# A change to a kernel

A Trainium2 kernel in Tile. Each change is traced through the code before it is run; then its result is given, and at the end why.

## The inputs

From the reference program:

~~~python
D_MODEL = 1024
BATCH = 1
SEQ = 1024
DEPTH = 2
N_META = 16
N_EVEN = (DEPTH + 1) // 2
N_ODD = DEPTH // 2
LRU_WIDTH = D_MODEL // 2
LRU_HEADS = 4
LRU_HEAD_DIM = LRU_WIDTH // LRU_HEADS
CONV_WIDTH = 4
LRU_C = 8.0
MLA_HEADS = 8
MLA_NOPE = 64
MLA_ROPE = 32
MLA_V = 64
MLA_Q_RANK = D_MODEL // 4
MLA_KV_RANK = D_MODEL // 8
ATTN_BLOCK = 128
EVEN_IN = 2 * LRU_WIDTH + MLA_Q_RANK + MLA_KV_RANK + MLA_ROPE
EVEN_MIX = LRU_WIDTH + MLA_HEADS * MLA_V
RET_HEADS = 4
RET_QK_DIM = D_MODEL // RET_HEADS
RET_V_DIM = 2 * RET_QK_DIM
RET_CHUNK = 128
RET_IN = 2 * RET_HEADS * RET_QK_DIM + 2 * RET_HEADS * RET_V_DIM
RET_MIX = RET_HEADS * RET_V_DIM
D_FF = 4 * D_MODEL
ROPE_BASE = 10000.0
DN_ALPHA = (2 * DEPTH) ** 0.25
DN_BETA = (8 * DEPTH) ** -0.25
EPS = 1e-5
NEG_INF = -1e30
kernel_name = 'hybrid_rglru_mla_retention_deepnorm'
_drawn_inputs = setup_inputs
def setup_inputs(seed: int = 0) -> dict:
    key = jax.random.key(seed)
    ks = iter(jax.random.split(key, 40))
    f32 = jnp.float32
    def nrm(shape, scale):
        return jax.random.normal(next(ks), shape, f32) * scale
    u = jax.random.uniform(next(ks), (N_EVEN, LRU_WIDTH), f32, minval=0.9, maxval=0.999)
    a_base = u ** (1.0 / LRU_C)
    lru_lambda = jnp.log(a_base) - jnp.log1p(-a_base)
    return {
        'x': nrm((BATCH, SEQ, D_MODEL), 1.0),
        'meta_tokens': nrm((N_META, D_MODEL), 1.0),
        'ev_w_in': nrm((N_EVEN, D_MODEL, EVEN_IN), D_MODEL ** -0.5),
        'ev_conv_w': nrm((N_EVEN, CONV_WIDTH, LRU_WIDTH), CONV_WIDTH ** -0.5),
        'ev_conv_b': nrm((N_EVEN, LRU_WIDTH), 0.02),
        'ev_w_rg_a': nrm((N_EVEN, LRU_HEADS, LRU_HEAD_DIM, LRU_HEAD_DIM), LRU_HEAD_DIM ** -0.5),
        'ev_b_rg_a': nrm((N_EVEN, LRU_WIDTH), 0.02),
        'ev_w_rg_x': nrm((N_EVEN, LRU_HEADS, LRU_HEAD_DIM, LRU_HEAD_DIM), LRU_HEAD_DIM ** -0.5),
        'ev_b_rg_x': nrm((N_EVEN, LRU_WIDTH), 0.02),
        'ev_lru_lambda': lru_lambda,
        'ev_q_norm_g': 1.0 + nrm((N_EVEN, MLA_Q_RANK), 0.02),
        'ev_w_uq': nrm((N_EVEN, MLA_Q_RANK, MLA_HEADS * (MLA_NOPE + MLA_ROPE)), MLA_Q_RANK ** -0.5),
        'ev_kv_norm_g': 1.0 + nrm((N_EVEN, MLA_KV_RANK), 0.02),
        'ev_w_ukv': nrm((N_EVEN, MLA_KV_RANK, MLA_HEADS * (MLA_NOPE + MLA_V)), MLA_KV_RANK ** -0.5),
        'ev_w_out': nrm((N_EVEN, EVEN_MIX, D_MODEL), DN_BETA * EVEN_MIX ** -0.5),
        'od_w_in': nrm((N_ODD, D_MODEL, RET_IN), D_MODEL ** -0.5),
        'od_w_out': nrm((N_ODD, RET_MIX, D_MODEL), DN_BETA * RET_MIX ** -0.5),
        'ln_mix_g': 1.0 + nrm((DEPTH, D_MODEL), 0.02),
        'ln_mix_b': nrm((DEPTH, D_MODEL), 0.02),
        'mlp_w1': nrm((DEPTH, D_MODEL, D_FF), D_MODEL ** -0.5),
        'mlp_w2': nrm((DEPTH, D_FF, D_MODEL), DN_BETA * D_FF ** -0.5),
        'ln_mlp_g': 1.0 + nrm((DEPTH, D_MODEL), 0.02),
        'ln_mlp_b': nrm((DEPTH, D_MODEL), 0.02),
    }
def setup_inputs(seed=0):
    import zlib
    import numpy as np
    out = dict(_drawn_inputs(seed))
    spreads = {}
    factors = {'ev_conv_b': 23.232,
     'ev_b_rg_a': 200.0,
     'ev_b_rg_x': 200.0,
     'ev_q_norm_g': 8.0,
     'ev_kv_norm_g': 8.0,
     'ev_w_rg_a': 30.456,
     'ev_lru_lambda': 23.488,
     'ev_conv_w': 8.0,
     'ev_w_rg_x': 8.0}
    for name, (base, spread) in spreads.items():
        noise = np.random.default_rng([zlib.crc32(name.encode()), seed]).standard_normal(out[name].shape)
        drawn = base * np.exp(spread * noise) if base else spread * noise
        out[name] = __import__('jax').numpy.asarray(drawn.astype(out[name].dtype))
    for name, factor in factors.items():
        out[name] = (out[name] * factor).astype(out[name].dtype)
    return out
~~~

## The kernel

This version passes the check below. Parts that the changes do not touch are left out, as marked.

~~~python
import math
from collections import deque
import numpy as np
import concourse.bass as bass
import concourse.tile as tile
from concourse import mybir
F32 = mybir.dt.float32
F32R = mybir.dt.float32r
AF = mybir.ActivationFunctionType
ALU = mybir.AluOpType
AX = mybir.AxisListType
P = 128
D = 1024
KT = D // P
META = 16
SEQ = 1024
T = META + SEQ
LRU = 512
HEADS = 8
RET = 4
FF = 4096
NB = FF // 512
ALPHA = 4.0 ** 0.25
EPS = 1e-5
SCALE = 96.0 ** -0.5
SLOT = T
NSLOT = 50
SPANS = [(0, 348), (348, 694), (694, 1040)]
HALVES = [(0, 512), (512, 1024)]
CHUNKS = [(0, 272), (272, 528), (528, 784), (784, 1040)]
CHUNKS_X = [(0, 256), (256, 512), (512, 768), (768, 1024)]
ATOK = [(128 * i, min(128 * i + 128, T)) for i in range(9)]
PARAMS = [
    ("cw", 16), ("cb", 4), ("ba", 4), ("bx", 4), ("lam", 4), ("qg", 2), ("kg", 1),
    ("g00", 8), ("b00", 8), ("g01", 8), ("b01", 8), ("g10", 8), ("b10", 8), ("g11", 8), ("b11", 8),
]
CONSTS = [("ident", 128), ("ones", 128), ("amask", 128), ("rmask", 128), ("ks", 36), ("eps", 1)]
def _offsets(fields):
    at, out = 0, {}
    for name, n in fields:
        out[name] = (at, n)
        at += n
    return out, at
def _mtiles(w):
    k, m = w.shape
    return np.ascontiguousarray(
        w.reshape(k // P, P, m // P, P).transpose(2, 1, 0, 3).reshape(m // P, P, k))
def _cols(v):
    return v.reshape(-1, P).T
def _rope_tables(half):
    inv = (10000.0 ** (-np.arange(half, dtype=np.float32) / np.float32(half)).astype(np.float64)).astype(np.float32)
    ang = (np.arange(T, dtype=np.float32)[:, None] * inv[None, :]).astype(np.float64)
    return np.cos(ang).astype(np.float32).T, np.sin(ang).astype(np.float32).T
def _shape_constants():
# ... lines 55 to 57 left out
    def put(name, v):
        a, n = off[name]
        c[:, a:a + n] = v
    idx = np.arange(P)
    put("ident", np.eye(P, dtype=np.float32))
    put("ones", 1.0 / D)
    put("amask", np.where(idx[None, :] <= idx[:, None], 0.0, -1e30))
    put("rmask", np.where(idx[None, :] >= idx[:, None], 1.0, 0.0))
    put("eps", EPS)
    lg = np.log((1.0 - 2.0 ** (-5.0 - np.arange(RET))).astype(np.float32)).astype(np.float64)
    ks = np.zeros((P, RET, 9))
    for j, (a, b) in enumerate(ATOK):
        ks[:b - a, :, j] = np.exp(-lg[None, :] * np.arange(a, b)[:, None]) / 16.0
    put("ks", ks.reshape(P, 36))
    out["consts"] = c
    co, si = _rope_tables(16)
    out["rope32"] = np.stack([np.tile(np.concatenate([co, co]), (4, 1)),
                              np.tile(np.concatenate([-si, si]), (4, 1))])
    co, si = _rope_tables(128)
    out["ropek"] = np.stack([co, si])
    g = np.exp(lg[:, None] * np.arange(META, T)[None, :])
    q = np.stack([co[:, META:], si[:, META:]]).astype(np.float64)
    out["ropeq"] = (q[None] * g[:, None, None, :]).astype(np.float32)
    return {k: np.ascontiguousarray(v, np.float32) for k, v in out.items()}
def _lay_out(inp):
    a = {}
    h = np.concatenate([inp["meta_tokens"], inp["x"][0]], axis=0)
    a["xT"] = h.reshape(T, KT, P).transpose(1, 2, 0)
    w = inp["ev_w_in"][0]
    a["win"] = _mtiles(w[:, :1408])
# ... lines 88 to 116 left out
    return {k: np.ascontiguousarray(v) for k, v in a.items()}
class _Slot:
    def __init__(self, t, i):
        self.t, self.i = t, i
    def __getitem__(self, key):
        return self.t[key]
    @property
    def f(self):
        return self.t.bitcast(F32)
class _Trunk:
    def __init__(self, tc, d, out, scratch, spill):
        self.tc, self.nc, self.d, self.out, self.scratch, self.spill = tc, tc.nc, d, out, scratch, spill
        self.n = 0
    def run(self):
        tc = self.tc
        with tc.tile_pool(name="const", bufs=1) as cp, tc.tile_pool(name="slots", bufs=1) as sp, \
                tc.tile_pool(name="psum", bufs=1, space=bass.MemoryType.PSUM) as pp:
            self.cp, self.sp, self.pp = cp, sp, pp
            self.free = deque(range(NSLOT))
            self.rr = {}
            self.plan()
            self.constants()
            x = self.load_x()
            y, acc = self.even_mixer(x)
            x, acc = self.mlp(0, y, acc, T, SPANS, CHUNKS, keep=False)
            x, acc = self.odd_mixer(x)
            self.mlp(1, x, acc, SEQ, HALVES, CHUNKS_X, keep=False, last=True)
    def name(self, s):
        self.n += 1
        return f"{s}_{self.n}"
    def slot(self, dt=F32, shape=(P, SLOT), rows=P):
        i = self.free.popleft()
        return _Slot(self.sp.tile(list(shape), dt, name=self.name("s"), tag=f"u{i}"), i)
    def drop(self, *slots):
        for s in slots:
            self.free.append(s.i)
    def bank(self, cls):
        i = self.rr.get(cls, 0)
        self.rr[cls] = i + 1
        tag = {"a": ("s0", "s1"), "b": ("s2", "s3"), "t": ("t0", "t1"),
               "all": ("s0", "s1", "s2", "s3")}[cls]
        tag = tag[i % len(tag)]
        shape = [P, 2, 512] if tag[0] == "t" else [P, 512]
        return self.pp.tile(shape, F32, name=self.name("p"), tag=tag)
    def plan(self):
        d = self.d
        u = []
        u += [d["win"][m] for m in (8, 9, 10)] + [d["wkpe"]]
        u += [d["win"][m] for m in (4, 5, 6, 7, 0)] + [d["wrg"]]
        u += [d["win"][m] for m in (1, 2, 3)] + [d["wuqp"], d["wuqn"], d["wukv"]]
        u += [d["wout0"][m] for m in range(8)]
        def mlp(l):
            w1 = [[d[f"w1_{l}"][4 * b + i] for i in range(4)] for b in range(NB)]
            w2 = [[d[f"w2_{l}"][4 * b + i] for i in range(4)] for b in range(NB)]
            o = list(w1[0])
            for b in range(NB):
                if b + 1 < NB:
                    o += w1[b + 1]
                o += w2[b]
            return o
        u += mlp(0)
        for h in range(RET):
            u += [d["wv1"][4 * h + i] for i in range(4)]
            u += [d["wk1"][2 * h + i] for i in range(2)]
            u += [d["wq1"][2 * h + i] for i in range(2)]
            u += [d["wg1"][4 * h + i] for i in range(4)]
        u += [d["wo1a"][m] for m in range(8)]
        u += [d["wo1b"][m] for m in range(8)]
        u += mlp(1)
        self.units = u
        self.raw, self.ready = {}, {}
        self.n_raw = self.n_ready = self.n_used = 0
    def _load(self):
        i = self.n_raw
        src = self.units[i]
        s = self.slot(F32, (P, 1024))
        n = src.shape[-1]
        self.nc.sync.dma_start(s[:, :n], src)
        self.raw[i] = (s, n)
        self.n_raw += 1
    def _split(self):
        i = self.n_ready
        s, n = self.raw.pop(i)
        hi, lo = self.slot(F32R, (P, 1024)), self.slot(F32R, (P, 1024))
        self.round(hi[:, :n], s[:, :n])
        self.nc.vector.tensor_sub(lo[:, :n], s[:, :n], hi.f[:, :n])
        self.drop(s)
        self.ready[i] = (hi, lo)
        self.n_ready += 1
    def round(self, out, in_):
        self.nc.scalar.copy(out, in_)
    def ahead(self, reserve, splits=3, raws=2):
        end = len(self.units)
        while self.n_ready < min(end, self.n_used + splits):
            need = 2 + (1 if self.n_raw <= self.n_ready else 0)
            if len(self.free) < need + reserve:
                break
            if self.n_raw <= self.n_ready:
                self._load()
            self._split()
        while self.n_raw < min(end, self.n_ready + raws) and len(self.free) > reserve:
            self._load()
    def weight(self, reserve=4, splits=2, raws=2):
        i = self.n_used
        if self.n_raw <= i:
            self._load()
        if self.n_ready <= i:
            self._split()
        self.n_used += 1
        self.ahead(reserve, splits, raws)
        return self.ready.pop(i)
    def mm3(self, ps, pairs):
        n = len(pairs)
        for i, ((wh, wl), (xh, xl)) in enumerate(pairs):
            self.nc.tensor.matmul(ps, wh, xh, start=(i == 0), stop=False)
            self.nc.tensor.matmul(ps, wh, xl, start=False, stop=False)
            self.nc.tensor.matmul(ps, wl, xh, start=False, stop=(i == n - 1))
    def gemm(self, ps, w, x, lo, hi, kts=None, k0=0):
        kts = range(len(x)) if kts is None else kts
        self.mm3(ps, [((w[0][:, (k0 + k) * P:(k0 + k + 1) * P], w[1][:, (k0 + k) * P:(k0 + k + 1) * P]),
                       (x[k][0][:, lo:hi], x[k][1][:, lo:hi])) for k in kts])
    def split(self, src, hi, lo, hif, lo_eng=None):
        self.round(hi, src)
        (lo_eng or self.nc.vector).tensor_sub(lo, src, hif)
    def constants(self):
        nc, d = self.nc, self.d
        for key, fields in (("params", PARAMS), ("consts", CONSTS)):
            off, n = _offsets(fields)
            t = self.cp.tile([P, n], F32, name=key)
            nc.gpsimd.dma_start(t, d[key])
            for name, (a, w) in off.items():
                setattr(self, name, t[:, a:a + w])
    def load_x(self):
# ... lines 250 to 252 left out
        for k in range(KT):
            raw, hi, lo = self.slot(), self.slot(F32R), self.slot(F32R)
            (nc.sync if k % 2 else nc.scalar).dma_start(raw[:, :], self.d["xT"][k])
            if k == 1:
                self._split()
# ... lines 258 to 265 left out
    def rstd(self, ps, scale, y, t, v):
        nc = self.nc
        nc.scalar.activation(y, ps, AF.Abs_reciprocal_sqrt, scale=scale, bias=self.eps)
        nc.vector.tensor_scalar(v, ps, -0.5 * scale, -0.5 * EPS, ALU.mult, ALU.add)
        nc.vector.tensor_mul(t, y, y)
        nc.vector.tensor_mul(t, t, v)
        nc.vector.scalar_tensor_tensor(y, t, 1.5, y, ALU.add, ALU.mult)
        return y
    def layer_norm(self, acc, lo, hi, g, b, x, keep, out=None):
        nc = self.nc
        w = hi - lo
        cols = slice(lo, hi)
        tmp, tmp2 = self.slot(), self.slot()
        s1 = tmp[:, 0:w]
# ... lines 280 to 284 left out
        nc.tensor.matmul(mean, self.ones, s1, start=True, stop=True)
# ... lines 286 to 312 left out
    def rows_of(self, x, func=AF.Copy, reserve=6):
        nc = self.nc
        w = self.weight(reserve=reserve)
        t = self.slot()
        for lo, hi in SPANS:
            ps = self.bank("all")[:, :hi - lo]
            self.gemm(ps, w, x, lo, hi)
            nc.scalar.activation(t[:, lo:hi], ps, func)
        self.drop(*w)
        return t
    def rope_tables(self):
        cs, sn = self.slot(), self.slot()
        self.nc.sync.dma_start(cs[:, :], self.d["rope32"][0])
        self.nc.sync.dma_start(sn[:, :], self.d["rope32"][1])
        return cs, sn
    def even_mixer(self, x):
# ... lines 329 to 333 left out
        kp, kph, kpl = self.slot(), self.slot(F32R), self.slot(F32R)
        for lo, hi in SPANS:
# ... lines 336 to 346 left out
        kn = self.latents(lat[2:], self.kg, 8.0)
# ... lines 348 to 386 left out
        for m in range(4):
# ... lines 388 to 393 left out
            nc.vector.tensor_tensor_scan(u[:, :], a[:, :], i[:, :], 0.0, ALU.mult, ALU.add)
            nc.gpsimd.tensor_mul(gate[m][:, :], gate[m][:, :], u[:, :])
            nc.sync.dma_start(self.spill[m], gate[m][:, :])
            self.drop(u, r, a, i, gate[m])
        y = self.attention(q, kn[0], kph, kpl)
        self.ahead(reserve=20)
        out = []
        for m in range(4):
            t = self.slot()
            nc.sync.dma_start(t[:, :], self.spill[m])
            h, l = self.slot(F32R), self.slot(F32R)
            self.split(t[:, :], h[:, :], l[:, :], h.f)
            self.drop(t)
            out.append((h, l))
        return self.out_proj(out + y)
    def softplus8(self):
        nc = self.nc
        t = self.cp.tile([P, 28], F32, name="sp")
        e, s, q, r, m, a, b = (t[:, 4 * i:4 * i + 4] for i in range(7))
        nc.scalar.activation(e, self.lam, AF.Abs)
        nc.scalar.activation(e, e, AF.Exp, scale=-1.0)
        nc.vector.tensor_scalar(s, e, 2.0, None, ALU.add)
        nc.vector.reciprocal(s, s)
        nc.vector.tensor_mul(s, s, e)
        nc.vector.tensor_mul(q, s, s)
        nc.vector.memset(r, 1.0 / 17)
        for n in (15, 13, 11, 9, 7, 5, 3, 1):
            nc.vector.tensor_mul(r, r, q)
            nc.vector.tensor_scalar(r, r, 1.0 / n, None, ALU.add)
        nc.vector.tensor_mul(r, r, s)
        nc.vector.tensor_scalar(m, self.lam, -1.0, 0.0, ALU.mult, ALU.max)
        nc.vector.tensor_scalar(r, r, 2.0, None, ALU.mult)
        nc.vector.tensor_add(m, m, r)
        nc.vector.tensor_scalar(a, m, 8.0, None, ALU.mult)
        nc.vector.tensor_scalar(b, m, -8.0, None, ALU.mult)
        return a, b
    def latents(self, lat, g, scale):
# ... lines 431 to 437 left out
        for lo, hi in SPANS:
            ps = self.bank("all")[:, :hi - lo]
            nc.tensor.matmul(ps, self.ones, s[:, lo:hi], start=True, stop=True)
            r = self.rstd(ps, scale, u[:, 0:hi - lo], u[:, 348:348 + hi - lo], s[:, lo:hi])
            for i, t in enumerate(lat):
                nc.vector.scalar_tensor_tensor(t[:, lo:hi], t[:, lo:hi], g[:, i:i + 1], r, ALU.mult, ALU.mult)
                h, l = out[i]
# ... lines 445 to 447 left out
    def queries(self, qn):
# ... lines 449 to 452 left out
        for j in range(2):
            f, h, l = self.slot(), self.slot(F32R), self.slot(F32R)
            for lo, hi in SPANS:
                t = self.bank("t")
                for n in range(2):
                    ps = t[:, n, :hi - lo]
# ... lines 459 to 462 left out
            nc.vector.tensor_add(f[:, :], f[:, :], h.f)
            nc.scalar.copy(h[:, :], f[:, :])
            nc.vector.tensor_sub(l[:, :], f[:, :], h.f)
            self.drop(f)
            pe.append((h, l))
        self.drop(*w, cs, sn)
        w = self.weight(reserve=12, splits=1, raws=0)
        q = []
        for g in range(4):
            ab = [(self.slot(F32R), self.slot(F32R)) for _ in range(2)]
            for lo, hi in SPANS:
                ps = self.bank("all")[:, :hi - lo]
                self.mm3(ps, [((w[0][:, 512 * k + 128 * g:][:, :P], w[1][:, 512 * k + 128 * g:][:, :P]),
                               (qn[k][0][:, lo:hi], qn[k][1][:, lo:hi])) for k in range(2)])
                self.nope(ps, ab, lo, hi)
            for e in range(2):
                j = (2 * g + e) % 4
                for n in range(2):
                    nc.gpsimd.dma_start(ab[e][n][64:96, :], pe[g // 2][n][32 * j:32 * j + 32, :])
            q += ab
        self.drop(*w)
        for t in pe + qn:
            self.drop(*t)
        return q
    def keys(self, kn, w, g, kph, kpl):
        ab = [(self.slot(F32R), self.slot(F32R)) for _ in range(2)]
        for e in range(2):
            for n, t in enumerate((kph, kpl)):
                self.nc.gpsimd.dma_start(ab[e][n][64:96, :], t[64:96, :])
        for lo, hi in SPANS:
            ps = self.bank("a")[:, :hi - lo]
            self.mm3(ps, [((w[0][:, 128 * g:128 * g + P], w[1][:, 128 * g:128 * g + P]),
                           (kn[0][:, lo:hi], kn[1][:, lo:hi]))])
            self.nope(ps, ab, lo, hi)
        return ab
    def attention(self, q, kn, kph, kpl):
        w = self.weight(reserve=50)
        ks, vs, y, todo = {}, {}, [], []
        ks[0] = self.keys(kn, w, 0, kph, kpl)
        vs[0] = self.values(kn, w, 0)
        for g in range(4):
            down, up = list(range(8, -1, -1)), list(range(9))
            for a, b in zip(down, up):
                todo += [(g, 0, a), (g, 1, b)]
        n = len(todo)
        p, pt, ops, left = {}, {}, {}, {}
        for g in range(4):
            for e in range(2):
                left[g, e] = [4, 4, 1]
        for t in range(-3, n):
            if 0 <= t + 3 < n:
                g, e, i = todo[t + 3]
                if g % 2 == 0 and g // 2 not in vs:
                    vs[g // 2] = self.values(kn, w, g // 2)
                if g not in ks:
                    ks[g] = self.keys(kn, w, g, kph, kpl)
                p[t + 3] = self.softmax(q[2 * g + e], ks[g][e], i)
            if 0 <= t + 1 < n:
                g, e, i = todo[t + 1]
                pt[t + 1] = self.turn(p.pop(t + 1), i)
            if t < 0:
                continue
            g, e, i = todo[t]
            if e == 0 and i == 8:
                y.append((self.slot(F32R), self.slot(F32R)))
            c = i // 4
            if (g, e, c) not in ops:
                ops[g, e, c] = self.bank("b")
            self.weigh(ops[g, e, c], pt.pop(t), vs[g // 2], (2 * g + e) % 4, i)
            left[g, e][c] -= 1
            if left[g, e][c] == 0:
                self.gather(ops.pop((g, e, c)), c, e, *y[g])
            if t % 18 == 17:
                for s in q[2 * g:2 * g + 2] + ks.pop(g):
                    self.drop(*s)
                if g % 2 == 1:
                    self.drop(*vs[g // 2])
        self.drop(*w, *kn, kph, kpl)
        return y
    def nope(self, ps, ab, lo, hi):
        nc = self.nc
        for e, rows in enumerate((slice(0, 64), slice(64, 128))):
            h, l = ab[e]
            nc.scalar.copy(h[0:64, lo:hi], ps[rows])
            nc.vector.tensor_sub(l[0:64, lo:hi], ps[rows], h.f[0:64, lo:hi])
    def values(self, kn, w, half):
        nc = self.nc
        v = [self.slot(F32R, (P, 4, 256)) for _ in range(5)]
        for i, (lo, hi) in enumerate(ATOK):
            n = hi - lo
            ps = self.bank("b")[:n, :256]
            c = slice(512 + 256 * half, 768 + 256 * half)
            self.mm3(ps, [((kn[0][:, lo:hi], kn[1][:, lo:hi]), (w[0][:, c], w[1][:, c]))])
            a, al = self.vtile(v, i)
            nc.scalar.copy(a[:n], ps)
            nc.vector.tensor_sub(al[:n], ps, a.bitcast(F32)[:n])
        return v
    def vtile(self, v, i):
        if i == 8:
            return v[4][:, 0, :], v[4][:, 1, :]
        return v[i // 4][:, i % 4, :], v[2 + i // 4][:, i % 4, :]
    def softmax(self, q, k, i):
        nc = self.nc
        rows = slice(0, 96)
        qa, nk = ATOK[i]
        r = nk - qa
        t = self.bank("t")
        if nk <= 512:
            parts = [(t[:r, 0, :nk], 0, nk)]
            views = [(t[:r, 0, :nk], 0, nk)]
        elif nk <= 1024:
            h = nk // 2
            parts = [(t[:r, 0, :h], 0, h), (t[:r, 1, :h], h, nk)]
            views = [(t[:r, :, :h], 0, nk)]
        else:
            e = self.bank("a")
            parts = [(t[:r, 0, :], 0, 512), (t[:r, 1, :], 512, 1024), (e[:r, :nk - 1024], 1024, nk)]
            views = [(t[:r, :, :], 0, 1024), (e[:r, :nk - 1024], 1024, nk)]
        for ps, a, b in parts:
            self.mm3(ps, [((q[0][rows, qa:nk], q[1][rows, qa:nk]), (k[0][rows, a:b], k[1][rows, a:b]))])
        ps, a, b = parts[-1]
        dg = ps[:, qa - a:nk - a]
        nc.vector.tensor_add(dg, dg, self.amask[:r, :r])
        p = self.slot()
        st = self.slot_small()
        mx, nb, ls, ri = (st[:r, n:n + 1] for n in range(4))
        for n, (vw, a, b) in enumerate(views):
            o = mx if n == 0 else nb
            nc.vector.reduce_max(o, vw, axis=AX.XY if len(vw.shape) == 3 else AX.X)
        if len(views) == 2:
            nc.vector.tensor_max(mx, mx, nb)
        nc.vector.tensor_scalar(nb, mx, -SCALE, None, ALU.mult)
        for n, (vw, a, b) in enumerate(views):
            o = p[:r, a:b]
            if len(vw.shape) == 3:
                o = o.rearrange("p (h n) -> p h n", h=2)
            nc.scalar.activation(o, vw, AF.Exp, scale=SCALE, bias=nb, accum_out=ls if n == 0 else mx)
        if len(views) == 2:
            nc.vector.tensor_add(ls, ls, mx)
        nc.vector.reciprocal(ri, ls)
        nc.gpsimd.tensor_scalar(p[:r, :nk], p[:r, :nk], ri, 1.0, ALU.mult, ALU.mult)
        return p
    def turn(self, p, i):
        nc = self.nc
        r = ATOK[i][1] - ATOK[i][0]
        kts = ATOK[:i + 1]
        out = []
        for c in range(0, len(kts), 4):
            grp = kts[c:c + 4]
            tp = self.bank("a").rearrange("p (j n) -> p j n", j=4)
            pt = self.slot(F32R, (P, 2, 4, 128))
            for j, (a, b) in enumerate(grp):
                nc.tensor.transpose(tp[:b - a, j, :r], p[:r, a:b], self.ident[:r, :r])
            n, m = grp[0][1] - grp[0][0], len(grp)
            nc.scalar.copy(pt[:n, 0, :m, :r], tp[:n, :m, :r])
            nc.vector.tensor_sub(pt[:n, 1, :m, :r], tp[:n, :m, :r], pt.f[:n, 0, :m, :r])
            out.append(pt)
        self.drop(p)
        return out
    def weigh(self, ops, pts, v, hv, i):
        nc = self.nc
        r = ATOK[i][1] - ATOK[i][0]
        oc = ops[:64, 128 * (i % 4):128 * (i % 4) + r]
        cc = slice(64 * hv, 64 * hv + 64)
        for j, (a, b) in enumerate(ATOK[:i + 1]):
            n = b - a
            vh, vl = self.vtile(v, j)
            pt = pts[j // 4]
            ph, pl = pt[:n, 0, j % 4, :r], pt[:n, 1, j % 4, :r]
            nc.tensor.matmul(oc, vh[:n, cc], ph, start=(j == 0), stop=False)
            nc.tensor.matmul(oc, vh[:n, cc], pl, start=False, stop=False)
            nc.tensor.matmul(oc, vl[:n, cc], ph, start=False, stop=(j == i))
        self.drop(*pts)
    def gather(self, ops, c, odd, yh, yl):
        nc = self.nc
        rows = slice(64, 128) if odd else slice(0, 64)
        a = 512 * c
        b = min(a + 512, T)
        nc.scalar.copy(yh[rows, a:b], ops[:64, :b - a])
        nc.vector.tensor_sub(yl[rows, a:b], ops[:64, :b - a], yh.f[rows, a:b])
    def slot_small(self):
        i = self.rr.get("small", 0)
        self.rr["small"] = i + 1
        return self.cp.tile([P, 4], F32, name=self.name("st"), tag=f"st{i % 6}")
    def out_proj(self, y):
        nc = self.nc
        acc = [self.slot() for _ in range(KT)]
        for m in range(KT):
            nc.gpsimd.dma_start(acc[m][:, :], self.d["xT"][m])
        ws = [self.weight(reserve=6, splits=8 - m) for m in range(KT)]
        for lo, hi in CHUNKS:
            for m in range(KT):
                ps = self.bank("b")[:, :hi - lo]
                self.gemm(ps, ws[m], y, lo, hi)
                nc.vector.scalar_tensor_tensor(acc[m][:, lo:hi], acc[m][:, lo:hi], ALPHA, ps, ALU.mult, ALU.add)
            if hi == T:
                for w in ws:
                    self.drop(*w)
            self.layer_norm(acc, lo, hi, self.g00, self.b00, y, True)
        return y, acc
    def mlp(self, l, x, acc, tt, spans, chunks, keep, last=False):
        nc = self.nc
        g, b_ = (self.g01, self.b01) if l == 0 else (self.g11, self.b11)
        def up(ps, r, h, lo, hi):
            nc.scalar.activation(r[:, lo:hi], ps, AF.Relu)
            nc.vector.tensor_mul(r[:, lo:hi], r[:, lo:hi], r[:, lo:hi])
            nc.scalar.copy(h[0][:, lo:hi], r[:, lo:hi])
            nc.vector.tensor_sub(h[1][:, lo:hi], r[:, lo:hi], h[0].f[:, lo:hi])
        def first_block(n):
            ws = [self.weight(reserve=4, splits=n - i) for i in range(n)]
            hs = [(self.slot(F32R), self.slot(F32R)) for _ in range(n)]
            rs = [self.slot() for _ in range(n)]
            for lo, hi in chunks:
                for i in range(n):
                    ps = self.bank("a")[:, :hi - lo]
                    self.gemm(ps, ws[i], x, lo, hi)
                    up(ps, rs[i], hs[i], lo, hi)
            for i in range(n):
                self.drop(*ws[i], rs[i])
            return hs
        def up_block(b):
            hs = first_block(3) if b == 0 else []
            for m in range(len(hs), 4):
                w = self.weight(reserve=3)
                h, r = (self.slot(F32R), self.slot(F32R)), self.slot()
                for lo, hi in spans:
                    ps = self.bank("a")[:, :hi - lo]
                    self.gemm(ps, w, x, lo, hi)
                    up(ps, r, h, lo, hi)
                self.drop(*w, r)
                hs.append(h)
            return hs
        def down(ps, m, lo, hi):
            nc.vector.tensor_add(acc[m][:, lo:hi], acc[m][:, lo:hi], ps)
        h = up_block(0)
        for b in range(NB):
            nxt = up_block(b + 1) if b + 1 < NB else None
            if b + 1 < NB:
                for m in range(0, KT, 2):
                    w = self.weight(reserve=3)
                    for j in range(2):
                        for lo, hi in spans:
                            ps = self.bank("b")[:, :hi - lo]
                            self.gemm(ps, w, h, lo, hi, k0=4 * j)
                            down(ps, m + j, lo, hi)
                    self.drop(*w)
            else:
                ws = [self.weight(reserve=4, splits=6 - m) for m in range(4)]
                for lo, hi in chunks:
                    for m in range(KT):
                        ps = self.bank("b")[:, :hi - lo]
                        self.gemm(ps, ws[m // 2], h, lo, hi, k0=4 * (m % 2))
                        down(ps, m, lo, hi)
                    if hi == tt:
                        for t in ws + h:
                            self.drop(*t)
                    self.layer_norm(acc, lo, hi, g, b_, x, keep, self.out if last else None)
            if b + 1 < NB:
                for t in h:
                    self.drop(*t)
            h = nxt
        if keep:
            return x, acc
        self.drop(*acc)
        return x, None
    def odd_mixer(self, x):
        nc, d = self.nc, self.d
        ck, sk = self.slot(), self.slot()
        nc.sync.dma_start(ck[:, :], d["ropek"][0])
        nc.sync.dma_start(sk[:, :], d["ropek"][1])
        kept = None
        for h in range(RET):
            v = self.ret_values(x)
            k = self.ret_rope(x, SPANS, 0, T, ck, sk)
            cq, sq = self.slot(F32, (P, SEQ)), self.slot(F32, (P, SEQ))
            nc.sync.dma_start(cq[:, :], d["ropeq"][h, 0])
            nc.sync.dma_start(sq[:, :], d["ropeq"][h, 1])
            q = self.ret_rope(x, HALVES, META, SEQ, cq, sq)
            self.drop(cq, sq)
# ... lines 742 to 765 left out
        acc = []
# ... lines 767 to 785 left out
        for lo, hi in CHUNKS_X:
# ... lines 787 to 795 left out
    def reload(self, h):
        out = []
        for m in range(4):
            t = (self.slot(F32R, (P, SEQ)), self.slot(F32R, (P, SEQ)))
            for n in range(2):
                self.nc.gpsimd.dma_start(t[n][:, :], self.scratch[4 * h + m, n])
            out.append(t)
        return out
# ... lines 804 to 807 left out
        for i, (lo, hi) in enumerate(ATOK):
# ... lines 809 to 818 left out
    def rtile(self, v, i):
        if i == 8:
            return v[8][:, 0, :], v[8][:, 1, :]
        return v[i // 2][:, i % 2, :], v[4 + i // 2][:, i % 2, :]
    def ret_rope(self, x, spans, off, n, cs, sn):
# ... lines 824 to 826 left out
        for lo, hi in spans:
            c = hi - lo
            t = self.bank("t")
            for j in range(2):
                self.gemm(t[:, j, :c], w[j], x, off + lo, off + hi)
# ... lines 832 to 837 left out
            nc.vector.tensor_add(b[:, 0, :c], b[:, 0, :c], a[:, 1, :c])
            for j, s in enumerate((a, b)):
                oh, ol = out[j]
                self.split(s[:, 0, :c], oh[:, lo:hi], ol[:, lo:hi], oh.f[:, lo:hi])
# ... lines 842 to 845 left out
    def retain(self, h, q, k, v):
        nc = self.nc
        o = [self.slot(F32, (P, SEQ)) for _ in range(4)]
        for half in range(2):
            base = 512 * half
            end = META + base + 512
            ops = [self.bank("t") for _ in range(2)]
            tiles = [(a, min(b, end)) for a, b in ATOK if a < end]
            def scores(j):
                a, b = tiles[j]
                r = b - a
                at = a - META - base
                lo = max(0, at)
                n = 512 - lo
                ps = self.bank("a")[:r, :n]
                self.mm3(ps, [((k[e][0][:, a:b], k[e][1][:, a:b]),
                               (q[e][0][:, base + lo:base + 512], q[e][1][:, base + lo:base + 512])) for e in range(2)])
                s = self.slot(F32R, (P, 2, 512))
                ks = self.ks[:r, 9 * h + j:9 * h + j + 1]
                m0 = lo - at
                d0 = max(0, r - m0)
                if d0:
                    f = self.slot(F32, (P, 128))
                    nc.vector.scalar_tensor_tensor(f[:r, :d0], ps[:, :d0], ks, self.rmask[:r, m0:r], ALU.mult, ALU.mult)
                    self.split(f[:r, :d0], s[:r, 0, :d0], s[:r, 1, :d0], s.f[:r, 0, :d0])
                    self.drop(f)
                if d0 < n:
                    nc.scalar.activation(s[:r, 0, d0:n], ps[:, d0:], AF.Copy, scale=ks)
                    nc.vector.scalar_tensor_tensor(s[:r, 1, d0:n], ps[:, d0:], ks, s.f[:r, 0, d0:n], ALU.mult, ALU.subtract)
                return s, r, lo, n
            cur = scores(0)
            for j in range(len(tiles)):
                nxt = scores(j + 1) if j + 1 < len(tiles) else None
                s, r, lo, n = cur
                vh, vl = self.rtile(v, j)
                for m in range(4):
                    ps = ops[m // 2][:, m % 2, lo:512]
                    c = slice(128 * m, 128 * m + 128)
                    nc.tensor.matmul(ps, vh[:r, c], s[:r, 0, :n], start=(j == 0), stop=False)
                    nc.tensor.matmul(ps, vh[:r, c], s[:r, 1, :n], start=False, stop=False)
                    nc.tensor.matmul(ps, vl[:r, c], s[:r, 0, :n], start=False, stop=(j == len(tiles) - 1))
                self.drop(s)
                cur = nxt
            for m in range(4):
                src, dst = ops[m // 2][:, m % 2, :], o[m][:, base:base + 512]
                if m % 2:
                    nc.vector.tensor_copy(dst, src)
                else:
                    nc.scalar.copy(dst, src)
        a, u, tmp = self.slot(F32, (P, SEQ)), self.slot(F32, (P, SEQ)), self.slot(F32, (P, SEQ))
        nc.scalar.activation(a[:, :], o[0][:, :], AF.Square)
# ... lines 897 to 899 left out
        nc.scalar.activation(tmp[:, :], o[3][:, :], AF.Square)
        nc.gpsimd.tensor_add(u[:, :], u[:, :], tmp[:, :])
        nc.vector.tensor_add(a[:, :], a[:, :], u[:, :])
        ps = self.bank("t")
        for lo, hi in HALVES:
            c = slice(lo, hi)
            nc.tensor.matmul(ps[:, lo // 512, :], self.ones, a[:, c], start=True, stop=True)
            r = self.rstd(ps[:, lo // 512, :], 2.0, u[:, c], tmp[:, c], a[:, c])
            for m in range(4):
                nc.vector.tensor_mul(o[m][:, c], o[m][:, c], r)
        self.drop(a, u, tmp)
        return o
def _build(nc, arrays):
    d = {}
    for name, a in arrays.items():
        d[name] = nc.dram_tensor(f"in_{name}", a.shape, F32, kind="ExternalInput").ap()
    out = nc.dram_tensor("out_0", (KT, P, SEQ), F32, kind="ExternalOutput").ap()
    scratch = nc.dram_tensor("y_scratch", (12, 2, P, SEQ), F32R, kind="Internal").ap()
    spill = nc.dram_tensor("r_scratch", (4, P, T), F32, kind="Internal").ap()
    with tile.TileContext(nc) as tc:
        _Trunk(tc, d, out, scratch, spill).run()
def kernel(**inputs):
    import concourse.bacc as bacc
    from concourse.bass_utils import run_bass_kernel_spmd
    arrays = _lay_out({k: np.asarray(v) for k, v in inputs.items()})
    arrays.update(_shape_constants())
    nc = bacc.Bacc("TRN2", target_bir_lowering=False, num_devices=1)
    _build(nc, arrays)
    r = run_bass_kernel_spmd(nc, [{f"in_{k}": v for k, v in arrays.items()}], core_ids=[0])
    y = r.results[0]["out_0"]
    return np.ascontiguousarray(y.transpose(2, 0, 1)).reshape(1, SEQ, D)
~~~

## The check

Each version is built for the chip and then run in the instruction-level simulator with its race detector on. The run must end, and the outputs must be finite and agree with the reference within bounds. A version can fail by a data race, a semaphore race, a deadlock, NaN or inf, wrong values, a read of memory that it has not written, or a refusal by the build. The simulator fills memory that was never written with NaN and refuses most reads of bytes that still belong to an earlier tile. Tile gives a tile its slot at its first write; tiles of one tag take their slots in the order in which the code first writes them, while other ready work may be reordered; a deadlock over slots is found when the kernel is built.

## Change 1, to the kernel above

~~~diff
--- before.py
+++ after.py
@@ -29,6 +29,9 @@
 HALVES = [(0, 512), (512, 1024)]
 CHUNKS = [(0, 272), (272, 528), (528, 784), (784, 1040)]
 CHUNKS_X = [(0, 256), (256, 512), (512, 768), (768, 1024)]
+LEAD = 4
+QT = 116
+QTOK = [(QT * i, min(QT * i + QT, T)) for i in range(9)]
 ATOK = [(128 * i, min(128 * i + 128, T)) for i in range(9)]
 PARAMS = [
     ("cw", 16), ("cb", 4), ("ba", 4), ("bx", 4), ("lam", 4), ("qg", 2), ("kg", 1),
@@ -133,6 +136,7 @@
                 tc.tile_pool(name="psum", bufs=1, space=bass.MemoryType.PSUM) as pp:
             self.cp, self.sp, self.pp = cp, sp, pp
             self.free = deque(range(NSLOT))
+            self.rings = [sp.ring(4 * SLOT, name=f"u{i}") for i in range(NSLOT)]
             self.rr = {}
             self.plan()
             self.constants()
@@ -146,7 +150,7 @@
         return f"{s}_{self.n}"
     def slot(self, dt=F32, shape=(P, SLOT), rows=P):
         i = self.free.popleft()
-        return _Slot(self.sp.tile(list(shape), dt, name=self.name("s"), tag=f"u{i}"), i)
+        return _Slot(self.rings[i].tile(list(shape), dt, name=self.name("s")), i)
     def drop(self, *slots):
         for s in slots:
             self.free.append(s.i)
@@ -154,7 +158,7 @@
         i = self.rr.get(cls, 0)
         self.rr[cls] = i + 1
         tag = {"a": ("s0", "s1"), "b": ("s2", "s3"), "t": ("t0", "t1"),
-               "all": ("s0", "s1", "s2", "s3")}[cls]
+               "all": ("s0", "s1", "s2", "s3"), "r": ("s0", "s1"), "c": ("s2",), "o": ("s3",)}[cls]
         tag = tag[i % len(tag)]
         shape = [P, 2, 512] if tag[0] == "t" else [P, 512]
         return self.pp.tile(shape, F32, name=self.name("p"), tag=tag)
@@ -484,60 +488,65 @@
         for t in pe + qn:
             self.drop(*t)
         return q
-    def keys(self, kn, w, g, kph, kpl):
+    def key_tiles(self, kph, kpl):
         ab = [(self.slot(F32R), self.slot(F32R)) for _ in range(2)]
         for e in range(2):
             for n, t in enumerate((kph, kpl)):
                 self.nc.gpsimd.dma_start(ab[e][n][64:96, :], t[64:96, :])
+        return ab
+    def keys(self, kn, w, g, ab):
         for lo, hi in SPANS:
-            ps = self.bank("a")[:, :hi - lo]
+            ps = self.bank("r")[:, :hi - lo]
             self.mm3(ps, [((w[0][:, 128 * g:128 * g + P], w[1][:, 128 * g:128 * g + P]),
                            (kn[0][:, lo:hi], kn[1][:, lo:hi]))])
             self.nope(ps, ab, lo, hi)
         return ab
     def attention(self, q, kn, kph, kpl):
         w = self.weight(reserve=50)
+        kb = [self.key_tiles(kph, kpl) for _ in range(2)]
+        self.drop(kph, kpl)
         ks, vs, y, todo = {}, {}, [], []
-        ks[0] = self.keys(kn, w, 0, kph, kpl)
+        ks[0] = self.keys(kn, w, 0, kb[0])
         vs[0] = self.values(kn, w, 0)
         for g in range(4):
-            down, up = list(range(8, -1, -1)), list(range(9))
-            for a, b in zip(down, up):
-                todo += [(g, 0, a), (g, 1, b)]
+            for a in range(9):
+                todo += [(g, 0, 8 - a), (g, 1, a)]
         n = len(todo)
-        p, pt, ops, left = {}, {}, {}, {}
-        for g in range(4):
-            for e in range(2):
-                left[g, e] = [4, 4, 1]
-        for t in range(-3, n):
-            if 0 <= t + 3 < n:
-                g, e, i = todo[t + 3]
-                if g % 2 == 0 and g // 2 not in vs:
+        sc, p, pt, acc = {}, {}, {}, None
+        L = LEAD
+        for t in range(-L, n):
+            if 0 <= t + L < n:
+                g, e, i = todo[t + L]
+                if g not in ks:
+                    ks[g] = self.keys(kn, w, g, kb[g % 2])
+                if g // 2 not in vs:
                     vs[g // 2] = self.values(kn, w, g // 2)
-                if g not in ks:
-                    ks[g] = self.keys(kn, w, g, kph, kpl)
-                p[t + 3] = self.softmax(q[2 * g + e], ks[g][e], i)
+                sc = self.scores(q[2 * g + e], ks[g][e], i)
             if 0 <= t + 1 < n:
-                g, e, i = todo[t + 1]
-                pt[t + 1] = self.turn(p.pop(t + 1), i)
+                pt[t + 1] = self.turn(p.pop(t + 1), todo[t + 1][2])
+            if 0 <= t + L < n:
+                p[t + L] = self.softmax(sc, todo[t + L][2])
             if t < 0:
                 continue
             g, e, i = todo[t]
-            if e == 0 and i == 8:
+            if t % 18 == 0:
                 y.append((self.slot(F32R), self.slot(F32R)))
-            c = i // 4
-            if (g, e, c) not in ops:
-                ops[g, e, c] = self.bank("b")
-            self.weigh(ops[g, e, c], pt.pop(t), vs[g // 2], (2 * g + e) % 4, i)
-            left[g, e][c] -= 1
-            if left[g, e][c] == 0:
-                self.gather(ops.pop((g, e, c)), c, e, *y[g])
+                acc = self.bank("o")
+            r = QTOK[i][1] - QTOK[i][0]
+            oc = acc[:64, 256 * e + 128 * (t // 2 % 2):][:, :r]
+            self.weigh(oc, pt.pop(t), vs[g // 2], (2 * g + e) % 4, i)
+            self.gather(oc, i, e, *y[g])
             if t % 18 == 17:
-                for s in q[2 * g:2 * g + 2] + ks.pop(g):
+                for s in q[2 * g:2 * g + 2]:
                     self.drop(*s)
+                if g == 2:
+                    for s in kb[0]:
+                        self.drop(*s)
                 if g % 2 == 1:
                     self.drop(*vs[g // 2])
-        self.drop(*w, *kn, kph, kpl)
+        for s in kb[1]:
+            self.drop(*s)
+        self.drop(*w, *kn)
         return y
     def nope(self, ps, ab, lo, hi):
         nc = self.nc
@@ -548,9 +557,9 @@
     def values(self, kn, w, half):
         nc = self.nc
         v = [self.slot(F32R, (P, 4, 256)) for _ in range(5)]
-        for i, (lo, hi) in enumerate(ATOK):
+        for i, (lo, hi) in enumerate(QTOK):
             n = hi - lo
-            ps = self.bank("b")[:n, :256]
+            ps = self.bank("r")[:n, :256]
             c = slice(512 + 256 * half, 768 + 256 * half)
             self.mm3(ps, [((kn[0][:, lo:hi], kn[1][:, lo:hi]), (w[0][:, c], w[1][:, c]))])
             a, al = self.vtile(v, i)
@@ -561,25 +570,32 @@
         if i == 8:
             return v[4][:, 0, :], v[4][:, 1, :]
         return v[i // 4][:, i % 4, :], v[2 + i // 4][:, i % 4, :]
-    def softmax(self, q, k, i):
-        nc = self.nc
+    def scores(self, q, k, i):
         rows = slice(0, 96)
-        qa, nk = ATOK[i]
+        qa, nk = QTOK[i]
         r = nk - qa
-        t = self.bank("t")
         if nk <= 512:
-            parts = [(t[:r, 0, :nk], 0, nk)]
-            views = [(t[:r, 0, :nk], 0, nk)]
+            t = self.bank("c")
+            parts = views = [(t[:r, :nk], 0, nk)]
         elif nk <= 1024:
+            t = self.bank("t")
             h = nk // 2
             parts = [(t[:r, 0, :h], 0, h), (t[:r, 1, :h], h, nk)]
             views = [(t[:r, :, :h], 0, nk)]
         else:
-            e = self.bank("a")
-            parts = [(t[:r, 0, :], 0, 512), (t[:r, 1, :], 512, 1024), (e[:r, :nk - 1024], 1024, nk)]
-            views = [(t[:r, :, :], 0, 1024), (e[:r, :nk - 1024], 1024, nk)]
+            t = self.bank("t")
+            e = self.bank("c")
+            h = qa // 2
+            parts = [(t[:r, 0, :h], 0, h), (t[:r, 1, :h], h, qa), (e[:r, :r], qa, nk)]
+            views = [(t[:r, :, :h], 0, qa), (e[:r, :r], qa, nk)]
         for ps, a, b in parts:
             self.mm3(ps, [((q[0][rows, qa:nk], q[1][rows, qa:nk]), (k[0][rows, a:b], k[1][rows, a:b]))])
+        return parts, views
+    def softmax(self, sc, i):
+        nc = self.nc
+        parts, views = sc
+        qa, nk = QTOK[i]
+        r = nk - qa
         ps, a, b = parts[-1]
         dg = ps[:, qa - a:nk - a]
         nc.vector.tensor_add(dg, dg, self.amask[:r, :r])
@@ -604,42 +620,47 @@
         return p
     def turn(self, p, i):
         nc = self.nc
-        r = ATOK[i][1] - ATOK[i][0]
-        kts = ATOK[:i + 1]
+        r = QTOK[i][1] - QTOK[i][0]
+        kts = QTOK[:i + 1]
         out = []
-        for c in range(0, len(kts), 4):
-            grp = kts[c:c + 4]
-            tp = self.bank("a").rearrange("p (j n) -> p j n", j=4)
+        g = -(-len(kts) // (-(-len(kts) // 4)))
+        for c in range(0, len(kts), g):
+            grp = kts[c:c + g]
+            tp = self.bank("r").rearrange("p (j n) -> p j n", j=4)
             pt = self.slot(F32R, (P, 2, 4, 128))
             for j, (a, b) in enumerate(grp):
                 nc.tensor.transpose(tp[:b - a, j, :r], p[:r, a:b], self.ident[:r, :r])
+                out.append((pt, j))
             n, m = grp[0][1] - grp[0][0], len(grp)
-            nc.scalar.copy(pt[:n, 0, :m, :r], tp[:n, :m, :r])
-            nc.vector.tensor_sub(pt[:n, 1, :m, :r], tp[:n, :m, :r], pt.f[:n, 0, :m, :r])
-            out.append(pt)
+            full = [j for j, (a, b) in enumerate(grp) if b - a == n]
+            for j0, j1, n in [(0, len(full), n)] + [(j, j + 1, b - a) for j, (a, b) in enumerate(grp) if b - a < n]:
+                nc.scalar.copy(pt[:n, 0, j0:j1, :r], tp[:n, j0:j1, :r])
+                nc.vector.tensor_sub(pt[:n, 1, j0:j1, :r], tp[:n, j0:j1, :r], pt.f[:n, 0, j0:j1, :r])
         self.drop(p)
         return out
-    def weigh(self, ops, pts, v, hv, i):
-        nc = self.nc
-        r = ATOK[i][1] - ATOK[i][0]
-        oc = ops[:64, 128 * (i % 4):128 * (i % 4) + r]
+    def weigh(self, oc, pts, v, hv, i):
+        nc = self.nc
+        r = QTOK[i][1] - QTOK[i][0]
         cc = slice(64 * hv, 64 * hv + 64)
-        for j, (a, b) in enumerate(ATOK[:i + 1]):
+        for j, (a, b) in enumerate(QTOK[:i + 1]):
             n = b - a
             vh, vl = self.vtile(v, j)
-            pt = pts[j // 4]
-            ph, pl = pt[:n, 0, j % 4, :r], pt[:n, 1, j % 4, :r]
+            pt, s = pts[j]
+            ph, pl = pt[:n, 0, s, :r], pt[:n, 1, s, :r]
             nc.tensor.matmul(oc, vh[:n, cc], ph, start=(j == 0), stop=False)
             nc.tensor.matmul(oc, vh[:n, cc], pl, start=False, stop=False)
             nc.tensor.matmul(oc, vl[:n, cc], ph, start=False, stop=(j == i))
-        self.drop(*pts)
-    def gather(self, ops, c, odd, yh, yl):
+        done = []
+        for pt, _ in pts:
+            if pt not in done:
+                done.append(pt)
+        self.drop(*done)
+    def gather(self, oc, i, odd, yh, yl):
         nc = self.nc
         rows = slice(64, 128) if odd else slice(0, 64)
-        a = 512 * c
-        b = min(a + 512, T)
-        nc.scalar.copy(yh[rows, a:b], ops[:64, :b - a])
-        nc.vector.tensor_sub(yl[rows, a:b], ops[:64, :b - a], yh.f[rows, a:b])
+        a, b = QTOK[i]
+        nc.scalar.copy(yh[rows, a:b], oc)
+        nc.vector.tensor_sub(yl[rows, a:b], oc, yh.f[rows, a:b])
     def slot_small(self):
         i = self.rr.get("small", 0)
         self.rr["small"] = i + 1
@@ -648,7 +669,7 @@
         nc = self.nc
         acc = [self.slot() for _ in range(KT)]
         for m in range(KT):
-            nc.gpsimd.dma_start(acc[m][:, :], self.d["xT"][m])
+            nc.sync.dma_start(acc[m][:, :], self.d["xT"][m])
         ws = [self.weight(reserve=6, splits=8 - m) for m in range(KT)]
         for lo, hi in CHUNKS:
             for m in range(KT):
@@ -916,7 +937,7 @@
     out = nc.dram_tensor("out_0", (KT, P, SEQ), F32, kind="ExternalOutput").ap()
     scratch = nc.dram_tensor("y_scratch", (12, 2, P, SEQ), F32R, kind="Internal").ap()
     spill = nc.dram_tensor("r_scratch", (4, P, T), F32, kind="Internal").ap()
-    with tile.TileContext(nc) as tc:
+    with tile.TileContext(nc, schedule_with_timeline_sim=True) as tc:
         _Trunk(tc, d, out, scratch, spill).run()
 def kernel(**inputs):
     import concourse.bacc as bacc
~~~

### Trace

1. Hunks in order.
 - Constants: `LEAD = 4`, `QT = 116`, `QTOK`, nine tiles.
 - `run`/`slot`: 50 rings of `4 * SLOT` = 4160 bytes replace the tags `u{i}`.
 - `bank`: classes "r" (s0, s1), "c" (s2), "o" (s3).
 - `key_tiles`/`keys`: two persistent key sets `kb`; rows 64:96 are loaded once.
 - `attention`: lead of 4, scores before turn before softmax, one `acc` bank per g.
 - `values`, `scores`, `softmax`, `turn`, `weigh`, `gather`: tiles of 116, new banks.
 - `out_proj`: `acc` loads move from gpsimd to sync.
 - `TileContext` gains `schedule_with_timeline_sim=True`.

2. Does QTOK cover T? Tiles 0 to 7 are 116 wide and end at 928. Tile 8 is (928, 1040), width 112. Coverage is exact, and no tile exceeds 128 partitions.

3. Do all slot shapes fit a ring? (P,1040) F32 takes 4160 bytes; (P,4,256), (P,2,4,128), (P,1024) and (P,2,512) take 4096; (P,128) takes 512. All fit in 4160. Space: 50 × 4160 = 208000. Params have 16+4·4+2+1+64 = 99 columns, 396 bytes. Consts have 128·4+36+1 = 549, 2196 bytes. `sp` adds 112 and six `st` tiles add 96, or 192 if padded to 32. The sum is about 210900, under about 208 KiB. A slot index leaves `self.free` while its tile is in use, so a ring needs to hold only one live tile. Placement inside a ring after a 512-byte tile is the allocator's matter; the old tile has been dropped by then.

4. `scores` by hand, as parts and diagonal.
 - i=0: nk=116, bank c, diagonal 0:116.
 - i=3: nk=464, still c, diagonal 348:464.
 - i=4: nk=580, h=290, bank t, both parts 290 wide; diagonal is 464-290=174 to 290.
 - i=7: nk=928, h=464; diagonal 812-464=348 to 464.
 - i=8: qa=928, h=464; parts 0:464, 464:928, and `e[:r, :r]` covers 928:1040; diagonal 0:112.

 Each part stays within 512 columns, so within one bank. The diagonal lies wholly in the last part each time, and `amask[:r, :r]` matches. Softmax writes p over 0:nk completely: for i=8 the 3-D view rearranges 928 as 2×464, then 112 more.

5. Does `softmax` still have all its names? `parts`, `views`, `qa`, `nk`, `r`, `nc` are set. The remaining lines use `views`, `r`, `nk`. `parts = views = [...]` is one list, and nothing mutates it.

6. Can bank c or t be needed while still held? `scores(t+4)` writes c or t; `turn(t+1)` uses only s0/s1; `softmax(t+4)` then reads. The next `scores` comes after that softmax in the code. For i=8 both t and c are taken and both are read in the same iteration. There is no cyclic hold: turn depends on an older p, not on these scores.

7. Is s3 shared while `acc` lives over 18 trips? Inside attention, `keys`, `values` and `turn` use "r", and scores use "c" or "t". Nothing else uses "o". For g=1, t=18 makes a new tile whose first write waits for the last gather of g=0, whose code is earlier. Later "b" and "all" users come after attention.

8. Do accumulation groups damage each other in `acc`? Column offset is `256 * e + 128 * (t // 2 % 2)`: t=0 at 0, t=1 at 256, t=2 at 128, t=3 at 384, t=4 at 0. Maximum end is 384+116=500. Each `weigh` begins with start=True and ends before the next `weigh` in program order. The Trainium skill's PSUM page says first_mm clears the bank's bits but not data, so closed groups keep their values. Only two groups open at once would be hurt. Could rescheduling interleave them? Both touch the same bank of one tile, and dependencies are tracked per bank, so queue order between them is kept. A gather by ScalarE and VectorE beside the next matmul in that bank is the collision case; the same bank-level tracking serializes engines. Reuse at t=4 follows gather(0).

9. `turn` grouping. len 1 to 4: one group. 5: g=3, groups 3+2. 7: 4+3. 8: 4+4. 9: ceil(9/4)=3 groups, g=3. At i=8 the last group is tiles 6, 7, 8: full=[0,1] with n=116, then (2,3,112). Nothing above row 112 of the short block is read, so the unwritten PSUM rows are avoided. Every earlier group is all full. Columns j*128 to j*128+r stay within the 512 of the bank.

10. `weigh` index: `out` gets one (pt, j) per key tile, so `pts[j]` matches QTOK[j]. `ph` has n rows and r columns, all written by the two copies. `vtile(v, j)` has 116 rows, or 112 for tile 8, written by `values` with the same QTOK. `done` uses identity since `_Slot` has no `__eq__`, so each slot is dropped once.

11. `gather`: oc is 64×r and a:b has width r. e=0 covers i=8..0 and e=1 covers i=0..8, so both row halves of y are complete. `y[g]` exists since t%18==0 is the first trip of g. Output rows 64:128 from source 0:64 are at 32-aligned starts.

12. Key sets. kb[0] serves g=0 and 2, kb[1] g=1 and 3. At t+4=36, `keys` rewrites rows 0:64 of kb[0]; the last g=0 scores were emitted at t+4=17, so each write waits on those reads. Rows 64:96 keep the position part, identical for every g, and `nope` writes only 0:64. Rows 96:128 are never read. kb[0] is dropped at t=53, after the last g=2 score (t+4=53). kb[1] is dropped at the end. kph and kpl are dropped after their eight copy DMAs in code order, so the next tile there waits.

13. Slot count. At t=0: q 16, w 2, kn 2, kb 8, vs 5, y 2 = 35; pt 3+1, p 3 gives 42. At t=34: q 12, w 2, kn 2, kb 8, vs 10, y 4 = 38; pt 1+3 and p 3 gives 45. 50 exist. Entry peak: q 16+w 2+kn 2+kph/kpl 2+kb 8 = 30. Outstanding raws come partly from omitted lines; the old code peaked at a like level (kph/kpl 2 plus two key sets 8, total 40 before p and pt), so the new level is not higher.

14. Lead indices. t=-4 makes p[0]; t=-1 turns 0 and t=0 weighs it. The last turn is at t=70 for 71. No pop precedes its entry.

15. `out_proj` on sync: `acc` loads are plain F32 copies, legal there. Could they block later weight loads for ever? They wait for tiles whose users precede them in code; those users need only earlier-issued weights. The DMA completion semaphore orders each against the readers.

16. The scheduler option changes choice of order only; tracked dependencies stay. What `ring` does beyond holding tiles is not fixed by the printed lines.

17. Weighing: no fault followed to failure. The riskiest new access is the single s3 bank holding successive groups beside gathers, closed by whole groups in sequence with alternating columns `128 * (t // 2 % 2)` and bank-level tracking. Residual doubt lies in the ring's behaviour and slot order under the new scheduling. The forecast is a pass.

Verdict before the run: it passes the check (chance of passing: 77 in 100).

### Result

The version passed the check.

## Why change 1 passed

A near version deadlocked:

~~~text
DeadlockException: Deadlock detected!
Tile s_784_5235 (needed by I-5243, InstDMACopy from kernel.py::672) is waiting for a slot of tag 'u25_89_2' of pool 'slots' (bufs=1); live tiles on the bytes of that tag's free slots: s_221_1734.
Tile s_785_5236 (needed by I-5244, InstDMACopy from kernel.py::672) is waiting for a slot of tag 'u26_90_2' of pool 'slots' (bufs=1); live tiles on the bytes of that tag's free slots: s_222_1735.
Tile s_786_5237 (needed by I-5245, InstDMACopy from kernel.py::672) is waiting for a slot of tag 'u24_88_6' of pool 'slots' (bufs=1); live tiles on the bytes of that tag's free slots: s_223_1736.
[cut]
~~~

From that version to this one:

~~~diff
--- before.py
+++ after.py
@@ -541,9 +541,9 @@
                     self.drop(*s)
                 if g == 2:
-                    for s in ks[1]:
+                    for s in kb[0]:
                         self.drop(*s)
                 if g % 2 == 1:
                     self.drop(*vs[g // 2])
-        for s in ks[2]:
+        for s in kb[1]:
             self.drop(*s)
         self.drop(*w, *kn)
~~~

The easiest place to break was the return of the two persistent key sets. Group g reads `kb[g % 2]`, so `kb[0]` ends with g=2 and `kb[1]` with g=3. At t=53 (g=2) scores have been emitted up to index 57; indices 58 to 71, fourteen calls, still read `kb[1]`. This version drops `kb[0]` there and `kb[1]` after the loop, behind every reader.

In the near version `ks[1]` is the same object as `kb[1]` and `ks[2]` the same as `kb[0]`. It therefore returned the live set at t=53 and kept the finished one. Later tiles could take rings whose key tiles later scores still had to read. The message shows tiles first written by the DMA at `kernel.py::672`, the `acc` load in `out_proj`, waiting on rings u24 to u26 where s_221 to s_223 are live. The message names no role for these and is cut.

The deciding rule, from code and message: a slot index may go back to `self.free` only after the last use of its tile in code order, or a new tile can wait on work placed behind it. Only the four dropped names differ. The build found the near version's cycle, so it gave no program for a chip; the simulator pass settles nothing about one.

The trace in hindsight. The forecast was right. Step 12 decided it: it matched each key set to its groups, set the last g=2 score at t+4=53 and found both drops behind their readers. Step 13's 45 at t=34 recounts correctly, outstanding raws apart, but is not the peak: at t=35 `turn(36)` adds three more slots, giving 38 + 3 + 3 + 3 = 47 of 50 before raws; the old kernel's count there is 40 + 3 + 3 + 3 = 49 before raws, so its conclusion stands. Step 17 called the s3 bank the riskiest place, whereas the near version broke at the key drops. Steps 3, 15 and 16 leaned on guesses about ring placement, queue blocking and the scheduler option; the build and simulator pass settle these for this kernel. Step 13 also rested partly on left-out lines.

To carry over. When a change makes alternating buffers persistent and returns their slot indices by hand, list the last reader of each set under the lookahead and check that each drop names that set and comes after that reader in code.
